# A change to a kernel

A Trainium2 kernel in raw Bass. Each change is traced through the code before it is run; then its result is given, and at the end why.

## The inputs

From the reference program:

~~~python
D_MODEL = 1024
BATCH = 1
SEQ = 128
DEPTH = 2
DEC_BATCH = 1
DEC_SEQ = 128
PAST_LEN = 128
GRID_W = 64
BLOCK = 128
WINDOW = 128
ROPE_BASE = 10000.0
A_HEADS = 8
A_KV_HEADS = 2
A_GROUP = A_HEADS // A_KV_HEADS
A_HEAD_DIM = 64
A_SCALE = A_HEAD_DIM ** -0.5
MLA_HEADS = 8
MLA_Q_RANK = 256
MLA_KV_RANK = 128
MLA_NOPE_DIM = 64
MLA_ROPE_DIM = 32
MLA_V_DIM = 64
MLA_SCALE = (MLA_NOPE_DIM + MLA_ROPE_DIM) ** -0.5
A_Q_W = A_HEADS * A_HEAD_DIM
A_KV_W = A_KV_HEADS * A_HEAD_DIM
AB_SPLITS = (A_Q_W, A_Q_W + A_KV_W, A_Q_W + 2 * A_KV_W,
             A_Q_W + 2 * A_KV_W + MLA_Q_RANK,
             A_Q_W + 2 * A_KV_W + MLA_Q_RANK + MLA_KV_RANK)
AB_IN_W = A_Q_W + 2 * A_KV_W + MLA_Q_RANK + MLA_KV_RANK + MLA_ROPE_DIM
AB_OUT_W = A_Q_W + MLA_HEADS * MLA_V_DIM
S5_WIDTH = D_MODEL
S5_GROUP_CH = 16
S5_GROUPS = S5_WIDTH // S5_GROUP_CH
S5_STATE = 64
N_EXPERTS = 64
TOP_K = 6
EXPERT_FF = 128
SHARED_FF = 128
ROUTED_SCALE = 2.5
N_EVEN = (DEPTH + 1) // 2
LN_EPS = 1e-5
~~~

The reference program's inputs, by name, type and shape:

~~~text
x_prompt: float32 [1, 128, 1024]
x_sample: float32 [1, 128, 1024]
c: float32 [1, 1024]
cache_attn_k: float32 [1, 1, 128, 2, 64]
cache_attn_v: float32 [1, 1, 128, 2, 64]
cache_mla_ckv: float32 [1, 1, 128, 128]
cache_mla_krope: float32 [1, 1, 128, 32]
state_ssm: float32 [1, 1, 2, 2, 64, 64]
c_ctx: float32 [1024]
ada_w: float32 [2, 1024, 6144]
ada_b: float32 [2, 6144]
ln_mix_g: float32 [2, 1024]
ln_mix_b: float32 [2, 1024]
ln_ffn_g: float32 [2, 1024]
ln_ffn_b: float32 [2, 1024]
w_in_ab: float32 [1, 1024, 1184]
attn_sink: float32 [1, 8]
mla_q_norm: float32 [1, 256]
mla_kv_norm: float32 [1, 128]
mla_w_uq: float32 [1, 256, 768]
mla_w_ukv: float32 [1, 128, 1024]
w_out_ab: float32 [1, 1024, 1024]
w_in_c: float32 [1, 1024, 1024]
s5_lam_re: float32 [1, 2, 64, 64]
s5_lam_im: float32 [1, 2, 64, 64]
s5_log_dt: float32 [1, 2, 64]
s5_b_re: float32 [1, 2, 64, 64, 16]
s5_b_im: float32 [1, 2, 64, 64, 16]
s5_c_re: float32 [1, 2, 64, 16, 64]
s5_c_im: float32 [1, 2, 64, 16, 64]
s5_d: float32 [1, 1024]
w_out_c: float32 [1, 1024, 2048]
router_w: float32 [2, 1024, 64]
router_bias: float32 [2, 64]
exp_w_gate: float32 [2, 64, 1024, 128]
exp_w_up: float32 [2, 64, 1024, 128]
exp_w_down: float32 [2, 64, 128, 1024]
sh_w_gate: float32 [2, 1024, 128]
sh_w_up: float32 [2, 1024, 128]
sh_w_down: float32 [2, 128, 1024]
~~~

## The kernel

This version passes the check below. Parts that the changes do not touch are left out, as marked.

~~~python
import math
from contextlib import ExitStack
import numpy as np
import concourse.bass as bass
from concourse import mybir
F32 = mybir.dt.float32
F32R = mybir.dt.float32r
U32 = mybir.dt.uint32
ALU = mybir.AluOpType
ACT = mybir.ActivationFunctionType
AX_X = mybir.AxisListType.X
P = 128
D = 1024
KD = D // P
TOK = 128
REQ = 2
# ... lines 17 to 33 left out
RING = 4
SLOT = 3 * KD * FF
SIDE = 8
# ... lines 37 to 42 left out
NAT = G5 // 4
# ... lines 44 to 107 left out
R_TRI = 0
# ... lines 109 to 114 left out
def gate_up_rows(inputs):
    halves = [np.asarray(inputs[k], dtype=np.float32).reshape(DEPTH, NE, P, D) for k in ("exp_w_gate", "exp_w_up")]
    return np.concatenate(halves, axis=3)
def build(nc, t, outs):
# ... lines 119 to 121 left out
    with top:
        def sb(name, shape, dt=F32, scope=top):
            return scope.enter_context(nc.sbuf_tensor(name, shape, dt))
        layer_sems = []
        def sem(name):
            layer_sems.append(nc.alloc_semaphore(name=name))
            return layer_sems[-1]
        def lasting_sem(name):
            return nc.alloc_semaphore(name=name)
        PS = top.enter_context(nc.psum_tensor("PS", [P, 8, 512], F32))
        table = sb("table", [P, T_W])
        ident = table[:, T_ID:T_ID + P]
        X = sb("X", [P, REQ, D])
        G = sb("G", [P, 2, REQ, D])
        COL = sb("COL", [P, 4, REQ, KD])
        eps = sb("eps", [P, 2])
        raw = [sb(f"raw{i}", [P, SLOT]) for i in range(RING)]
        gate_rows = nc.dram_tensor("gate_rows", [DEPTH, NE, REQ * TOK], F32, kind="Internal").ap()
        ada_rows = nc.dram_tensor("ada_rows", [10, REQ, D], F32, kind="Internal").ap()
# ... lines 141 to 155 left out
            links["act"] += 1
            ins.then_inc(act_link, 1)
            act.wait_ge(act_link, links["act"])
        def dve_step(dve, ins):
            links["dve"] += 1
            ins.then_inc(dve_link, 1)
            dve.wait_ge(dve_link, links["dve"])
        def store(eng, out, in_):
# ... lines 164 to 169 stand in the diff
        part_landed = [sem(f"part_slice_landed{j}") for j in range(SIDE)]
        part_bias_landed, part_used = sem("part_bias_landed"), sem("part_slices_used")
        part_ready, part_stored = sem("part_rows_ready"), sem("part_rows_stored")
        PARTS = [(0, 2), (0, 3), (0, 4), (0, 5), (1, 0), (1, 1), (1, 2), (1, 3), (1, 4), (1, 5)]
        def part_slice(sp, w, k, slot, landed):
            l, part = PARTS[w]
            view = t["ada_w"][l].rearrange("(p k) n -> p k n", k=KD)
            sp.dma_start(slot, view[:, k, part * D:(part + 1) * D]).then_inc(landed, 16)
        def part_bias(sp, w, bias, landed):
            l, part = PARTS[w]
            for r in range(REQ):
                sp.dma_start(bias[r:P:32, :], t["ada_b"][l, part * D:(part + 1) * D].rearrange("(q n) -> q n", q=4)).then_inc(landed, 16)
        def part_product(pe, bank, k, slot, col=0, first=0, last=KD - 1):
            for q in range(4):
                mm = pe.matmul(PS[32 * q:32 * q + 32, bank, col:col + 256], cs[:, k, :], slot[:, q * 256:q * 256 + 256],
                               start=(k == first), stop=(k == last), skip_group_check=True)
            return mm
        def part_rows(dve, w, rows, bank, bias, col=0):
            return dve.scalar_tensor_tensor(rows[:, :], PS[:, bank, col:col + 256], 1.0 if PARTS[w][1] in (1, 4) else 0.0, bias[:, :], ALU.add, ALU.add)
        def part_store(sp, w, rows, stored):
            for r in range(REQ):
                sp.dma_start(ada_rows[w, r].rearrange("(q n) -> q n", q=4), rows[r:P:32, :]).then_inc(stored, 16)
        def part_columns(sp, w, landed):
            s = {0: 0, 1: 1, 3: 2, 4: 3}[PARTS[w][1]]
            for r in range(REQ):
                sp.dma_start(COL[:, s, r, :], ada_rows[w, r].rearrange("(p k) -> p k", k=KD)).then_inc(landed, 16)
        def part_gate(sp, w, landed, tile=None):
            tile = G[:, PARTS[w][1] // 3, :, :] if tile is None else tile
            for r in range(REQ):
                sp.dma_start(tile[:, r, :], ada_rows[w, r:r + 1, :].partition_broadcast(P)).then_inc(landed, 16)
        class Modulate:
            def __init__(self, name, s, scope, columns_ready=None, channel=lambda k: slice(k, D, KD), hl=None):
# ... lines 202 to 217 left out
            def scalar(self, act):
                act.wait_ge(*self.columns_ready)
                for k in range(KD):
                    if k % 4 == 0:
                        act.wait_ge(self.turned, k // 4 + 1)
                    act.activation(self.HT[:, k, 0:TOK], PS[:, k // 4, k % 4 * P:k % 4 * P + P], ACT.Identity,
                                   bias=COL[:, self.s, 0, k:k + 1], scale=COL[:, self.s + 1, 0, k:k + 1]).then_inc(self.mod[0], 1)
                act.wait_ge(self.mod[0], KD)
                act.activation(self.h[:, :, 0:TOK], self.HT[:, :, 0:TOK], ACT.Copy).then_inc(self.hi[0], 1)
# ... lines 227 to 245 left out
        class Norm:
            def __init__(self, name, l, ffn, banks, out_ready, scope, g_ap, b_ap, tmp=None, gb=None, gate=None, small=None):
                self.name, self.l, self.ffn, self.banks, self.out_ready = name, l, ffn, banks, out_ready
                self.gb = sb(name + "_gain_bias", [P, 2, D], F32, scope) if gb is None else gb
                self.gate = G[:, ffn, :, :] if gate is None else gate
                self.tmp = sb(name + "_tmp", [P, REQ, D], F32, scope) if tmp is None else tmp
# ... lines 252 to 264 left out
            def vector(self, dve):
# ... lines 266 to 271 left out
                def summed(r):
                    dve_step(dve, dve.scalar_tensor_tensor(self.tmp[:, r, :], X[:, r, :], ALPHA, self.tmp[:, r, :], ALU.mult, ALU.add,
                                                           accum_out=self.st[:, r, 0:1]))
                    dve.tensor_scalar(self.st[:, r, 1:2], self.st[:, r, 0:1], 1.0 / D, None, ALU.mult).then_inc(self.mean, 1)
                    dve.tensor_scalar(self.st[:, r, 2:3], self.st[:, r, 0:1], -1.0 / D, None, ALU.mult).then_inc(self.mean, 1)
# ... lines 277 to 284 left out
                dve.wait_ge(gate_landed[self.l][self.ffn], 32)
# ... lines 286 to 295 left out
            def scalar(self, act):
                act.wait_ge(s_eps, 1)
                act_step(act, act.activation(self.rs[:, 0, 3:4], eps[:, 0:1], ACT.Sqrt))
                for r in range(REQ):
                    act.wait_ge(self.mean, 2 * r + 2)
                    act.activation(PS[:, self.banks[2 * r]:self.banks[2 * r] + 2, :].rearrange("p b n -> p (b n)"), self.tmp[:, r, :], ACT.Square,
                                   bias=self.st[:, r, 2:3], accum_out=self.mv[:, r, 0:1]).then_inc(self.var, 1)
                    act.wait_ge(self.var, r + 1)
                    act.activation(self.rs[:, r, 0:1], self.mv[:, r, 0:1], ACT.Sqrt, bias=eps[:, 0:1], scale=1.0 / D).then_inc(self.std, 1)
        class Project:
            def __init__(self, name, w, width, count, bank, lh, ll, scope, evac):
                self.name, self.width, self.count, self.bank, self.lh, self.ll, self.evac = name, width, count, bank, lh, ll, evac
                self.view = w.rearrange("(p k) n -> p k n", k=KD)
                self.wh = [sb(f"{name}_wh{i}", [P, KD, width], F32R, scope) for i in range(2)]
                self.wl = [sb(f"{name}_wl{i}", [P, KD, width], F32R, scope) for i in range(2)]
                self.landed = [sem(f"{name}_landed{i}") for i in range(RING)]
                self.hi, self.lo = sem(name + "_high"), sem(name + "_low")
                self.mm = sem(name + "_multiplied")
                self.ready = [sem(f"{name}_out{r}") for r in range(REQ)]
            def raw(self, b):
                return raw[b % RING][:, 0:KD * self.width].rearrange("p (k n) -> p k n", k=KD)
            def load(self, sp, b):
                sp.dma_start(self.raw(b), self.view[:, :, b * self.width:(b + 1) * self.width]).then_inc(self.landed[b % RING], 16)
# ... lines 319 to 323 left out
            def sync(self, sp):
                for b in range(RING, self.count):
                    sp.wait_ge(self.lo, b - RING + 1)
                    self.load(sp, b)
            def high(self, act, b):
                act.wait_ge(self.landed[b % RING], 16 * (b // RING + 1))
                wait(act, self.mm, 2 * (b - 1))
                if b == 0 and self.half_hi:
                    act.activation(self.wh[0][:, 0:KD // 2, :], self.raw(0)[:, 0:KD // 2, :], ACT.Copy).then_inc(self.half_hi, 1)
                    act.activation(self.wh[0][:, KD // 2:, :], self.raw(0)[:, KD // 2:, :], ACT.Copy).then_inc(self.hi, 1)
                    return
                act.activation(self.wh[b % 2][:, :, :], self.raw(b), ACT.Copy).then_inc(self.hi, 1)
# ... lines 336 to 347 left out
            def scalar(self, act, first=0):
                for b in range(first, self.count + 1):
                    if b < self.count:
                        self.high(act, b)
                        self.act_between(act, b)
                    if b and self.evac:
                        act.wait_ge(self.mm, 2 * b - 1)
                        self.evac(act, b - 1, 0).then_inc(self.ready[0], 1)
            def vector(self, dve, first=0):
                for b in range(first, self.count + 1):
                    if b < self.count:
                        self.low(dve, b)
                        self.dve_between(dve, b)
                    if b and self.evac:
                        dve.wait_ge(self.mm, 2 * b)
                        self.evac(dve, b - 1, 1).then_inc(self.ready[1], 1)
# ... lines 364 to 392 left out
        class Turn:
            def __init__(self, name, src, oh, ol):
                self.src, self.oh, self.ol = src, oh, ol
                self.turned, self.hi, self.lo = sem(name + "_turned"), sem(name + "_high"), sem(name + "_low")
# ... lines 397 to 403 left out
            def scalar(self, act):
                for q in range(4):
                    act.wait_ge(self.turned, q + 1)
                    act.activation(self.oh[:, q % 2 * 4:q % 2 * 4 + 4, q // 2 * TOK:q // 2 * TOK + TOK],
                                   PS[:, q, :].rearrange("p (k t) -> p k t", k=4), ACT.Copy).then_inc(self.hi, 1)
            def vector(self, dve):
                for q in range(4):
                    dve.wait_ge(self.hi, q + 1)
                    at = (slice(None), slice(q % 2 * 4, q % 2 * 4 + 4), slice(q // 2 * TOK, q // 2 * TOK + TOK))
                    dve.tensor_tensor(self.ol[at], PS[:, q, :].rearrange("p (k t) -> p k t", k=4), self.oh[at].bitcast(F32),
                                      ALU.subtract).then_inc(self.lo, 1)
        class Attend:
            def __init__(self, name, QT, KT, V, dim, scale, sink, merged, at, bufs):
                self.n, self.QT, self.KT, self.V, self.dim, self.scale, self.sink, self.merged, self.at = \
                    name, QT, KT, V, dim, scale, sink, merged, at
                self.Pb, self.PT = bufs
                self.st = sb(name + "_softmax", [P, 8, REQ, H], F32, mix_scope[0])
                self.scores, self.maxed = sem(name + "_scores"), sem(name + "_negmax")
                self.probs, self.tot, self.es = sem(name + "_probs"), sem(name + "_rowsums"), sem(name + "_sink_exp")
                self.pturn, self.pt = sem(name + "_probs_turned"), [sem(f"{name}_probsT{i}") for i in range(2)]
                self.pv, self.done = sem(name + "_values"), sem(name + "_merged")
# ... lines 425 to 493 left out
            def scalar(self, act):
# ... lines 495 to 504 left out
                for c in (0, 2, 4):
                    act.wait_ge(self.pturn, c + 1)
                    bank = [6, 7, 0, 1, 2, 3][c]
                    act.activation(self.PT[:, 4 * c * P:4 * (c + 1) * P], PS[:, bank, :], ACT.Copy).then_inc(self.pt[0], 1)
        mix_scope = [None]
        s5_spilled = lasting_sem("s5_tables_spilled")
        class S5Tables:
            MU, MU_1, MU2, MU_2, MU4, MU_4, MU3, MU_3, LAM, COEF, Q, LAM4, LAM8, LAM3, LAM5, W1 = range(16)
            DT, SINES, BASE, POWERS, MORE, PACKED, TABLES = 1, 5, 3, 4, 6, 7, 1
            def __init__(self, scope, mod, in0):
# ... lines 515 to 532 left out
            def load(self, sp):
                sp.dma_start(self.par[:, :, :], t["s5_par"]).then_inc(self.landed, 16)
                sp.dma_start(self.x0[:, :, :, :].rearrange("p a i q -> p (a i q)"), t["s5_x0"]).then_inc(self.landed, 16)
            def store(self, sp):
                sp.wait_ge(self.made, self.POWERS)
                sp.dma_start(rows_d.rearrange("p a x -> p (a x)"), self.powers).then_inc(s5_spilled, 16)
                sp.wait_ge(self.spill, self.TABLES)
                sp.dma_start(pf_d, self.pack[:, :, :]).then_inc(s5_spilled, 16)
                sp.dma_start(sc_d, self.sc[:, :]).then_inc(s5_spilled, 16)
                sp.wait_ge(s5_spilled, 48)
# ... lines 543 to 622 left out
            def more(self, dve):
# ... lines 624 to 639 left out
            def tables(self, act):
# ... lines 641 to 644 left out
                act.activation(pk[1][:, :, :, 1, :], pk[1][:, :, :, 0, :], ACT.Copy, scale=-1.0).then_inc(act_link, 1)
# ... lines 646 to 661 left out
                act.activation(pk[1][:, :, :, 0, :], pk[1][:, :, :, 1, :], ACT.Copy).then_inc(self.spill, 1)
# ... lines 663 to 691 left out
        def mixer0(project_in, project_out_holder):
            proj, merged = project_in.proj, project_in.merged
            ring, ring_landed = project_in.ring, project_in.ring_landed
            ckv, kcv, krc, norms, sink = project_in.ckv, project_in.kcv, project_in.krc, project_in.norms, project_in.sink
            landed = project_in.inputs_landed
            with ExitStack() as scope:
# ... lines 698 to 708 left out
                w_landed, w_used = [sem(f"mix0_slice_landed{j}") for j in range(RING)], sem("mix0_slices_used")
# ... lines 710 to 712 left out
                def mix0_slice(sp, k):
                    sp.dma_start(raw[k % RING][:, 0:2 * D], w_view[:, k, 0:2 * D]).then_inc(w_landed[k % RING], 16)
                with nc.Block() as block:
                    @block.sync
                    def _(sp):
# ... lines 718 to 727 left out
                        for k in range(RING, KD):
                            sp.wait_ge(w_used, k - RING + 1)
                            mix0_slice(sp, k)
                            if k == RING:
                                sp.wait_ge(b_zero, 2)
                                for r in range(REQ):
                                    sp.dma_start(bias0[r:P:32, :], t["ada_b"][0, 0:2 * D].rearrange("(q n) -> q n", q=4)).then_inc(b_landed, 16)
                        for j in range(RING):
                            sp.wait_ge(w_used, RING + j + 1)
# ... lines 737 to 753 left out
                    def _(pe):
                        pe.wait_ge(cond_ready, 1)
                        for k in range(KD):
                            pe.wait_ge(w_landed[k % RING], 16 * (k // RING + 1))
# ... lines 758 to 773 left out
                    def _(act):
                        act.wait_ge(c_landed, 32)
                        act.wait_ge(c_zero, 1)
                        act.activation(cs[:, :, 0:REQ], craw[:, :, :].rearrange("p r k -> p k r"), ACT.Silu).then_inc(cond_ready, 1)
                        s5.scalar(act)
                        mod.scalar(act)
                        pr.p.act_between = lambda act, b: s5.tables(act) if b == 3 else None
                        pr.p.scalar(act)
                        act.wait_ge(pr.p.ready[0], pr.p.count)
                    @block.vector
                    def _(dve):
                        dve.memset(cs[:, :, :], 0.0).then_inc(c_zero, 1)
                        dve.memset(bias0[:, :], 0.0).then_inc(b_zero, 1)
                        dve.memset(project_in.bias[:, :], 0.0).then_inc(b_zero, 1)
# ... lines 788 to 803 left out
                    def _(pool):
                        s5.gpsimd(pool)
            with ExitStack() as scope:
# ... lines 807 to 809 left out
                QT = sb("QT", [QK, REQ, H, TOK], F32, scope)
                KT = sb("KT", [QK, H, 3, TOK], F32, scope)
# ... lines 812 to 819 left out
                rows, bias, bias_landed = project_in.rows, project_in.bias, project_in.bias_landed
# ... lines 821 to 831 left out
                proj_v = proj
                atA = Attend("attA", QT, lambda h, s, n: KT[0:HD, h // GRP, s:s + n, :],
                             lambda h, s: (proj[:, s, A_V + h // GRP * HD:A_V + (h // GRP + 1) * HD] if s < 2
                                           else kcv[:, 1, h // GRP * HD:(h // GRP + 1) * HD]),
                             HD, SC_A, sink[:, :], merged, 0, (Pb, PT))
                atM = Attend("attM", QT, lambda h, s, n: KT[0:QK, h, s:s + n, :], lambda h, s: VM[:, s, h, :],
                             QK, SC_M, None, merged, H * HD, (Pb, PT))
                def part(pe, w, bank):
                    for k in range(KD):
                        pe.wait_ge(ring_landed[k], 16 * (w + 1))
                        part_product(pe, bank, k, ring[k]).then_inc(r_used, 1)
                def part_out(dve, w, bank):
                    dve.wait_ge(r_used, SIDE * (w + 1))
                    dve.wait_ge(bias_landed, 32 * (w + 1))
                    wait(dve, r_stored, 32 * w)
                    part_rows(dve, w, rows, bank, bias).then_inc(r_ready, 1)
                def part_next(sp, w):
                    for k in range(SIDE):
                        sp.wait_ge(r_used, SIDE * (w - 1) + k + 1)
                        part_slice(sp, w, k, ring[k], ring_landed[k])
                def part_away(sp, w):
                    sp.wait_ge(r_ready, w + 1)
                    part_store(sp, w, rows, r_stored)
                    if w < 2:
                        part_bias(sp, w + 1, bias, bias_landed)
                    sp.wait_ge(r_stored, 32 * (w + 1))
                    if w == 0:
                        part_gate(sp, w, gate_landed[0][0])
                    else:
                        part_columns(sp, w, ffn0_columns)
                for w, at in ((1, atA), (2, atM)):
                    at.pe_between = lambda pe, w=w: part(pe, w, 1)
                    at.pe_resume = lambda pe, w=w: pe.wait_ge(r_ready, w + 1)
                    at.dve_between = lambda dve, w=w: part_out(dve, w, 1)
# ... lines 866 to 879 left out
                def a_copy(eng, q):
# ... lines 881 to 887 left out
                    if q % 2 == 0:
                        eng.activation(dst, src, ACT.Copy).then_inc(a_t[0], 1)
                    else:
                        eng.tensor_copy(dst, src).then_inc(a_t[1], 1)
                def kv_copy(eng, i):
# ... lines 893 to 896 left out
                    if i % 2 == 0:
                        eng.activation(KM[:, i // 2, hs, 0:NOPE], v[:, :, 0:NOPE], ACT.Copy)
                        eng.activation(VM[:, i // 2, hs, :], v[:, :, NOPE:], ACT.Copy).then_inc(kv_e[0], 1)
# ... lines 900 to 903 left out
                def m_copy(eng, q):
# ... lines 905 to 907 left out
                    if q % 2 == 0:
                        eng.activation(dst, src, ACT.Copy).then_inc(m_t[0], 1)
                    else:
                        eng.tensor_copy(dst, src).then_inc(m_t[1], 1)
                with nc.Block() as block:
                    @block.sync
                    def _(sp):
                        store(sp, k_out[0, 0].rearrange("k h d -> k (h d)"), proj[:, 0, A_K:A_V])
                        store(sp, v_out[0, 0].rearrange("k h d -> k (h d)"), proj[:, 0, A_V:A_CQ])
                        store(sp, kr_out[0, 0], proj[:, 0, A_KR:W_AB])
                        part_next(sp, 1)
                        part_away(sp, 0)
                        sp.wait_ge(rmsed, 4)
                        store(sp, ckv_out[0, 0], ckv[:, 0, :])
                        part_next(sp, 2)
                        part_away(sp, 1)
                        for b in range(1, RING):
# ... lines 925 to 931 stand in the diff
                        for r in range(REQ):
                            act.activation(junk[:, 0:RQ], proj[:, r, A_CQ:A_CKV], ACT.Square, accum_out=rms[:, 0, 2 * r:2 * r + 1]).then_inc(sq, 1)
                            act.wait_ge(sq, 2 * r + 1)
                            act.activation(junk[:, 0:RKV], proj[:, r, A_CKV:A_KR], ACT.Square, accum_out=rms[:, 0, 2 * r + 1:2 * r + 2]).then_inc(sq, 1)
                            act.wait_ge(sq, 2 * r + 2)
                        act.wait_ge(msq, 2)
                        act.activation(rms[:, 2, :], rms[:, 1, :], ACT.Sqrt).then_inc(std, 1)
                        for q in (0, 2, 4):
# ... lines 940 to 942 left out
                        for q in range(2):
                            act.wait_ge(c_turn, q + 1)
                            if q == 0:
                                act.activation(cqT[:, :, :, :], PS[:, 6, :].rearrange("p (k r t) -> p k r t", k=2, r=2), ACT.Copy).then_inc(cT, 1)
                            else:
                                act.activation(ckvT[:, :, :], PS[:, 7, 0:3 * TOK].rearrange("p (s t) -> p s t", s=3), ACT.Copy).then_inc(cT, 1)
                        for i in range(4):
                            act.wait_ge(qm_mm, i + 1)
                            act.activation(QM[:, i // 2, i % 2 * 4:i % 2 * 4 + 4, :], PS[:, i, 0:4 * QK].rearrange("p (h d) -> p h d", h=4),
                                           ACT.Copy).then_inc(qm, 1)
# ... lines 953 to 958 left out
                    @block.vector
                    def _(dve):
                        rotate(dve, proj[:, 1, 0:A_V].rearrange("p (h d) -> p h d", d=HD), H + KV, HD // 4, table[:, T_RA:T_RM]).then_inc(roped, 1)
                        part_out(dve, 0, 7)
                        dve.wait_ge(roped, 1)
                        rotate(dve, proj[:, 1, A_KR:W_AB].unsqueeze(1), 1, ROPE // 4, table[:, T_RM:T_IO]).then_inc(kr_roped, 1)
# ... lines 965 to 970 left out
                        for r in range(REQ):
                            dve.scalar_tensor_tensor(cq[:, r, :], proj[:, r, A_CQ:A_CKV], rms[:, 0, 2 * r:2 * r + 1], norms[:, 0:RQ],
                                                     ALU.mult, ALU.mult).then_inc(rmsed, 1)
                            dve.scalar_tensor_tensor(ckv[:, r, :], proj[:, r, A_CKV:A_KR], rms[:, 0, 2 * r + 1:2 * r + 2], norms[:, RQ:],
                                                     ALU.mult, ALU.mult).then_inc(rmsed, 1)
                        dve.wait_ge(kr_roped, 1)
                        for s in range(3):
                            src = krc[:, :] if s == 2 else proj[:, s, A_KR:W_AB]
# ... lines 979 to 992 left out
                    @block.tensor
                    def _(pe):
# ... lines 995 to 997 left out
                        for q in range(4):
                            for i in range(4):
                                h = q % 2 * 4 + i
                                mm = pe.transpose(PS[0:HD, q, i * P:(i + 1) * P], proj[:, q // 2, h * HD:(h + 1) * HD], ident)
                            mm.then_inc(a_turn, 1)
                        for g in range(KV):
                            for s in range(3):
                                src = kcv[:, 0, g * HD:(g + 1) * HD] if s == 2 else proj[:, s, A_K + g * HD:A_K + (g + 1) * HD]
# ... lines 1006 to 1049 left out
        class In0:
            def __init__(self, scope):
                self.proj = sb("proj", [P, REQ, W_AB], F32, scope)
                self.merged = sb("merged", [P, REQ, D], F32, scope)
# ... lines 1054 to 1056 left out
                self.krc = sb("cache_kr", [P, ROPE], F32, scope)
                self.norms = sb("norm_gains", [P, RQ + RKV], F32, scope)
                self.sink = sb("sink_b", [P, H], F32, scope)
                self.inputs_landed = sem("attn_inputs_landed")
                side = sb("part_slices", [P, SIDE - 2, D], F32, scope)
                self.ring = [side[:, j, :] for j in range(SIDE - 2)] + [G[:, 1, r, :] for r in range(REQ)]
                self.ring_landed = part_landed
                self.bias = sb("part_bias", [P, 256], F32, scope)
                self.rows = sb("part_rows", [P, 256], F32, scope)
# ... lines 1066 to 1071 stand in the diff
            first_own = len(layer_sems)
            with ExitStack() as outer:
                in0 = In0(outer)
                wi = ab_width()
                def evac_in(eng, b, r):
                    src = PS[:, (2 * b + r) % 8, 0:wi]
                    dst = in0.proj[:, r, b * wi:(b + 1) * wi]
                    return eng.activation(dst, src, ACT.Copy) if r == 0 else eng.tensor_copy(dst, src)
                w_in_holder = LateProject("w_in_ab", t["w_in_ab"][0], wi, 4, lambda b, r: PS[:, (2 * b + r) % 8, 0:wi], None, None, evac_in)
                w_in_holder.view = t["w_in_ab"][0].rearrange("(k p) n -> p k n", p=P)
                in0.p = w_in_holder
                in0.alloc = w_in_holder.alloc
                w_out = LateProject("w_out_ab", t["w_out_ab"][0], 256, 4,
                                    lambda b, r: PS[:, 4 + 2 * r + b // 2, b % 2 * 256:b % 2 * 256 + 256], None, None, None)
                mixer0(in0, w_out)
                with ExitStack() as scope:
                    MTh = sb("mergedT_h", [P, KD, REQ * TOK], F32R, scope)
                    MTl = sb("mergedT_l", [P, KD, REQ * TOK], F32R, scope)
# ... lines 1090 to 1113 stand in the diff
                            w_out.vector(dve)
                            norm.vector(dve)
            nc.clear_and_free_semaphores(layer_sems[first_own:])
            del layer_sems[first_own:]
            nc.all_engine_barrier()
        class LateProject(Project):
            def __init__(self, name, w, width, count, bank, lh, ll, evac, landed=None):
                self.name, self.width, self.count, self.bank, self.lh, self.ll, self.evac = name, width, count, bank, lh, ll, evac
                self.view = w.rearrange("(p k) n -> p k n", k=KD)
                self.landed = landed or [sem(f"{name}_landed{i}") for i in range(RING)]
                self.hi, self.lo = sem(name + "_high"), sem(name + "_low")
                self.mm = sem(name + "_multiplied")
                self.ready = [sem(f"{name}_out{r}") for r in range(REQ)]
# ... lines 1127 to 1133 stand in the diff
                self.bias = sb("side_bias", [P, 256], F32, scope)
                self.rows = sb("side_rows", [P, 256], F32, scope)
# ... lines 1136 to 1141 stand in the diff
                    self.load(sp, m)
            def traffic(self, act, i):
                for m in (2 * i, 2 * i + 1):
                    if 0 <= m < N_SIDE * SIDE - RING:
                        act.wait_ge(part_used, SIDE * W_SIDE + m + 1)
                        self.load(act, m + RING)
# ... lines 1148 to 1169 stand in the diff
                dve.wait_ge(part_used, SIDE * W_SIDE + 2 * i)
                if chunk == 0:
                    dve.wait_ge(part_bias_landed, 32 * (w + 1))
                    dve.wait_ge(part_stored, 32 * w)
                    part_rows(dve, w, self.rows, 2, self.bias, 256).then_inc(part_ready, 1)
                else:
# ... lines 1176 to 1185 stand in the diff
            PAIRED = FIRST_F - 2
            def __init__(self, scope, spare):
                mem = G[:, :, :, :].rearrange("p a r d -> p (a r d)")
                at = lambda a, n: mem[:, a:a + n]
                self.TM = at(0, 512)
                self.FT = [at(512 + 1024 * i, 1024) for i in range(2)]
                self.EX = [at(2560 + 512 * u, 512) for u in range(2)]
                self.EI = [at(3584 + 192 * b, 192) for b in range(2)]
# ... lines 1194 to 1211 left out
            def first(self, sp):
                for a in range(2):
                    self.load_e(sp, a)
# ... lines 1215 to 1241 left out
            def away(self, act, i, n):
# ... lines 1243 to 1249 left out
                act.activation(out[:, 2 * h:2 * h + 2, u, :], self.turn_at(h).rearrange("p (q x) -> p q x", q=2), ACT.Copy).then_inc(self.e_out, 1)
# ... lines 1251 to 1313 left out
            def vector(self, dve, i, half):
                if i < NAT:
                    self.into_state(dve, i, half)
                m = self.pair(i)
                if m is not None:
                    self.from_state(dve, 2 * m + half)
# ... lines 1320 to 1330 left out
        class Taps:
            def __init__(self):
                mem = G[:, :, :, :].rearrange("p a r d -> p (a r d)")
                self.centre, self.skip = mem[:, 2560:2816], mem[:, 2816:3072]
                self.landed, self.centre_made, self.stored = sem("s5_centre_landed"), sem("s5_centre_made"), sem("s5_taps_stored")
            def gpsimd(self, pool):
# ... lines 1337 to 1347 left out
                rows = taps[:, :, :, :].rearrange("p s a c -> p s (a c)")
                for q in range(4):
                    kt = kt_d[q].rearrange("t c x -> c t x")
                    pool.dma_start(kt[:, 0:CH, :], rows[32 * q:32 * q + C5, :, :]).then_inc(self.stored, 16)
                    pool.dma_start(kt[:, CH:2 * CH - 1, :], rows[32 * q + C5:32 * q + 2 * C5, 1:CH, :]).then_inc(self.stored, 16)
        class Channels:
            def __init__(self, name, s, HT, columns_ready):
                self.s, self.HT, self.columns_ready = s, HT, columns_ready
                self.turned = sem(name + "_turned")
                self.mod = [sem(f"{name}_modulated{r}") for r in range(REQ)]
# ... lines 1358 to 1364 left out
            def scalar(self, act):
                act.wait_ge(*self.columns_ready)
                for k in range(KD):
                    if k % 4 == 0:
                        act.wait_ge(self.turned, k // 4 + 1)
                    act.activation(self.HT[:, k, 0:TOK], PS[:, k // 4, k % 4 * P:k % 4 * P + P], ACT.Identity,
                                   bias=COL[:, self.s, 0, k:k + 1], scale=COL[:, self.s + 1, 0, k:k + 1]).then_inc(self.mod[0], 1)
            def vector(self, dve):
                dve.wait_ge(*self.columns_ready)
                for k in range(KD):
                    if k % 4 == 0:
                        dve.wait_ge(self.turned, k // 4 + 3)
                    dve.tensor_scalar(self.HT[:, k, TOK:], PS[:, 2 + k // 4, k % 4 * P:k % 4 * P + P],
                                      COL[:, self.s + 1, 1, k:k + 1], COL[:, self.s, 1, k:k + 1], ALU.mult, ALU.add).then_inc(self.mod[1], 1)
        class SparseMoe:
# ... lines 1380 to 1383 left out
            def __init__(self, l):
                self.l = l
                self.up_landed = [sem(f"moe{l}_up_landed{i}") for i in range(3)]
                self.down_landed = [sem(f"moe{l}_down_landed{i}") for i in range(3)]
                self.extra_up_landed = [sem(f"moe{l}_extra_up_landed{i}") for i in range(2)]
                self.extra_down_landed = [sem(f"moe{l}_extra_down_landed{i}") for i in range(2)]
            def expert(self, e):
                return t["exp_gate_up"][self.l, e], t["exp_w_down"][self.l, e]
            def load_up(self, sp, tile, source, landed):
                sp.dma_start(tile[:, 0:2 * D], source).then_inc(landed, 16)
            def load_down(self, sp, tile, source, landed):
                sp.dma_start(tile[:, 2 * D:3 * D], source).then_inc(landed, 16)
# ... lines 1396 to 1403 left out
            def run(self, prefetch, final):
# ... lines 1405 to 1407 left out
                with ExitStack() as scope:
                    ring = raw + [sb(f"{n}tile{q}", [P, SLOT], F32, scope) for q in range(8 if l else 4)]
# ... lines 1410 to 1412 left out
                    if l:
                        shared_at, side, s5 = 10, None, None
                        HT = columns(ring[11][:, 0:2 * D])
                        xg = [columns(G[:, i, :, :].rearrange("p r d -> p (r d)")) for i in range(2)]
                    else:
# ... lines 1418 to 1420 left out
                        HT = columns(spare[:, :])
# ... lines 1422 to 1459 left out
                    rest = (ring[4], ring[5], ring[6]) if l else (spare, xg[0][:, :, :].rearrange("p k t -> p (k t)"), ring[4])
                    gate_rows_of = rows_of(rest[2]) if l else xh[:, :, :, :].bitcast(F32).rearrange("p r k t -> p r (k t)")
                    norm = Norm(f"ln_ffn{l}", l, 1, [4, 5, 6, 7],
                                lambda e, r: e.wait_ge(*((s["combined"], steps) if r else (s["first_request_done"], 1))), scope,
                                t["ln_ffn_g"][l:l + 1, :], t["ln_ffn_b"][l:l + 1, :],
                                tmp=rows_of(rest[0]), gb=rows_of(rest[1]), gate=gate_rows_of, small=route[:, R_TRI:R_TRI + 36])
# ... lines 1466 to 1469 left out
                    with nc.Block() as block:
                        @block.sync
                        def _(sp):
                            sp.dma_start(rw, t["router_w"][l].rearrange("(p k) e -> p k e", k=KD)).then_inc(s["router_landed"], 16)
                            sp.dma_start(rb, t["router_bias"][l:l + 1, :].partition_broadcast(P)).then_inc(s["router_landed"], 16)
                            for a, k in enumerate(("sh_w_gate", "sh_w_up")):
                                sp.dma_start(shared[:, a * D:(a + 1) * D], t[k][l].rearrange("(p k) f -> p (k f)", k=KD)).then_inc(s["shared_up_landed"], 16)
# ... lines 1477 to 1505 left out
                            if side:
                                s5.finish(sp)
                                sp.wait_ge(part_stored, 32 * (W_SIDE + N_SIDE))
                            if final:
                                for r in range(REQ):
                                    sp.wait_ge(norm.done[r], 1)
# ... lines 1512 to 1514 left out
                        def _(pool):
# ... lines 1516 to 1523 left out
                            def rows(i, q, at, table, landed):
# ... lines 1525 to 1537 left out
                        def _(act):
# ... lines 1539 to 1588 left out
                        def _(dve):
# ... lines 1590 to 1684 left out
                        def _(pe):
# ... lines 1686 to 1757 left out
                            for i in range(steps):
# ... lines 1759 to 1814 left out
                                if building(i):
                                    pe.wait_ge(part_ready, W_SIDE + 1 + i)
# ... lines 1817 to 1840 left out
        def run_layer1():
            with ExitStack() as scope:
                w_in = LateProject("w_in_c", t["w_in_c"][0], 256, 4, lambda b, r: PS[:, (2 * b + r) % 8, 0:256], None, None, None, w_in_c_landed)
                w_out = LateProject("w_out_c", t["w_out_c"][0], 256, 8,
# ... lines 1845 to 1852 left out
                V = sb("s5_rows", [P, 2048], F32, scope)
                MF = sb("s5_inside", [P, 2 * 2048], F32, scope)
# ... lines 1855 to 1876 left out
                norm = Norm("ln_mix1", 1, 0, [0, 1, 4, 5], lambda e, r: e.wait_ge(glu, 2 * r + 2), scope, t["ln_mix_g"][1:2, :], t["ln_mix_b"][1:2, :],
                            tmp=MF[:, 2048:4096].rearrange("p (r d) -> p r d", r=REQ), gb=MF[:, 0:2048].rearrange("p (r d) -> p r d", r=2))
# ... lines 1879 to 1915 left out
                with nc.Block() as block:
                    @block.sync
                    def _(sp):
# ... lines 1919 to 1924 left out
                        def rows(b):
# ... lines 1926 to 1958 left out
                        for j in range(RING):
                            sp.wait_ge(w_out.lo, 5 + j)
                            moes[1].load_weights(sp, 0, j)
                    @block.tensor
                    def _(pe):
# ... lines 1964 to 2027 left out
                        w_out.pe_before = lambda pe, b: pe.wait_ge(g_lo, 1) if b == 0 else None
                        w_out.pe_half = lambda pe, b, r: pe.wait_ge(g_lo, 2) if b == 0 and r == 0 else None
                        w_out.tensor(pe)
                    @block.scalar
                    def _(act):
# ... lines 2033 to 2071 left out
                        act.wait_ge(w_out.mm, 16)
# ... lines 2073 to 2078 left out
                    def _(pool):
                        inside_taps.gpsimd(pool)
                    @block.vector
                    def _(dve):
# ... lines 2083 to 2103 left out
                        for j in range(NC5):
                            x = sc[:, 512:768] if j == 0 else X5[:, j % 2, :]
                            A = A5[:, 0, :]
# ... lines 2107 to 2113 left out
                            else:
                                first = A.rearrange("p (a i q r) -> p a i q r", a=NAT, i=2, q=4)[:, :, :, :, 0]
# ... lines 2116 to 2139 left out
        w_in_c_landed = [lasting_sem(f"w_in_c_landed{i}") for i in range(RING)]
        et_prefetched = [lasting_sem(f"s5_et_prefetched{i}") for i in range(RING)]
# ... lines 2142 to 2184 left out
~~~

## The check

Each version is built for the chip and then run in the instruction-level simulator with its race detector on. The run must end, and the outputs must be finite and agree with the reference within bounds. A version can fail by a data race, a semaphore race, a deadlock, NaN or inf, wrong values, a read of memory that it has not written, or a refusal by the build. The simulator fills memory that was never written with NaN and refuses most reads of bytes that still belong to an earlier tile. The race detector takes semaphore waits and drains, with what follows from them, as order. Queue order serves between TensorE's matmuls and transposes, except in the row-tile case below; on another engine it does not order a compute instruction's write after an earlier compute instruction's read, whatever the distance. It also counts as data races, when nothing orders them, two engines on one PSUM bank and 32-partition quadrant, reads included; two matmuls from different row tiles of one tiling mode into one bank and quadrant; and two Pool instructions in which different Q7 cores both read or both write the same 16 partitions, the cores being counted from each operand's start partition. A wait on an engine's compute instruction covers its earlier compute instructions. Most reads of SBUF or PSUM bytes last written under another tensor's name are refused, padding included.

## Change 1, to the kernel above

~~~diff
--- before.py
+++ after.py
@@ -164,6 +164,7 @@
             n_out[0] += 16
             eng.dma_start(out, in_).then_inc(s_out, 16)
         cs = sb("conditioning", [P, KD, 32])
+        late_rows = G[:, 1, 0, 0:512].rearrange("p (n x) -> p n x", n=2)
         cond_ready = lasting_sem("conditioning_ready")
         ffn0_columns, mix1_columns, ffn1_columns = [lasting_sem(n + "_columns_landed") for n in ("ffn0", "mix1", "ffn1")]
         gate_landed = [[lasting_sem(f"gate_{n}{l}_landed") for n in ("mix", "ffn")] for l in range(DEPTH)]
@@ -925,7 +926,9 @@
                             project_out_holder.load(sp, b)
                         sp.wait_ge(kv_mm, 6)
                         project_out_holder.load(sp, 0)
+                        part_next(sp, 3)
                         part_away(sp, 2)
+                        part_bias(sp, 3, bias, bias_landed)
                         sp.wait_ge(s_out, n_out[0])
                     @block.scalar
                     def _(act):
@@ -1066,6 +1069,61 @@
                 self.bias_landed = part_bias_landed
             def alloc(self, scope):
                 pass
+        class EarlyParts:
+            def __init__(self, in0, scope):
+                self.in0 = in0
+                more = sb("part_more_slices", [P, SIDE - REQ, D], F32, scope)
+                self.more = [more[:, j, :] for j in range(SIDE - REQ)] + [in0.proj[:, r, 0:D] for r in range(REQ)]
+                self.bias = sb("part_late_bias", [P, 2, 256], F32, scope)
+                self.zeroed, self.landed = sem("part_late_bias_zeroed"), sem("part_more_landed")
+                self.copied, self.raised = sem("part_rows_copied"), sem("part_bias_raised")
+            def load(self, sp):
+                for k in range(SIDE):
+                    part_slice(sp, 5, k, self.more[k], self.landed)
+                sp.wait_ge(self.zeroed, 2)
+                for n in range(2):
+                    part_bias(sp, 4 + n, self.bias[:, n, :], part_bias_landed)
+                for k in range(SIDE):
+                    sp.wait_ge(part_used, SIDE * 3 + k + 1)
+                    part_slice(sp, 4, k, self.in0.ring[k], part_landed[k])
+            def store(self, sp):
+                sp.wait_ge(part_ready, 4)
+                part_store(sp, 3, self.in0.rows, part_stored)
+                sp.wait_ge(part_stored, 32 * 4)
+                for n in range(2):
+                    sp.wait_ge(part_ready, 5 + n)
+                    part_store(sp, 4 + n, late_rows[:, n, :], part_stored)
+            def first(self, pe):
+                for k in range(KD):
+                    pe.wait_ge(part_landed[k], 16 * 4)
+                    part_product(pe, 7, k, self.in0.ring[k]).then_inc(part_used, 1)
+            def rest(self, pe):
+                for k in range(KD):
+                    pe.wait_ge(part_landed[k], 16 * 5)
+                    part_product(pe, 0, k, self.in0.ring[k]).then_inc(part_used, 1)
+                pe.wait_ge(self.landed, 16 * SIDE)
+                for k in range(KD):
+                    part_product(pe, 1, k, self.more[k]).then_inc(part_used, 1)
+            def vector(self, dve):
+                dve.wait_ge(part_used, SIDE * 4)
+                dve.wait_ge(part_bias_landed, 32 * 4)
+                dve.wait_ge(part_stored, 32 * 3)
+                part_rows(dve, 3, self.in0.rows, 7, self.in0.bias).then_inc(part_ready, 1)
+            def scalar(self, act):
+                for n in range(2):
+                    act.wait_ge(part_used, SIDE * (5 + n))
+                    act.activation(late_rows[:, n, :], PS[:, n, 0:256], ACT.Copy).then_inc(self.copied, 1)
+            def gpsimd(self, pool):
+                for n in range(2):
+                    pool.memset(self.bias[:, n, :], 0.0).then_inc(self.zeroed, 1)
+                pool.wait_ge(part_bias_landed, 32 * 6)
+                pool.tensor_scalar(self.bias[:, 1, :], self.bias[:, 1, :], 1.0, None, ALU.add).then_inc(self.raised, 1)
+                pool.wait_ge(part_ready, 4)
+                for n in range(2):
+                    pool.wait_ge(self.copied, n + 1)
+                    if n:
+                        pool.wait_ge(self.raised, 1)
+                    pool.tensor_tensor(late_rows[:, n, :], late_rows[:, n, :], self.bias[:, n, :], ALU.add).then_inc(part_ready, 1)
         def ab_width():
             return W_AB // 4
         def run_layer0():
@@ -1090,24 +1148,36 @@
                     w_out.lh, w_out.ll = MTh, MTl
                     w_out.alloc(scope)
                     turn = Turn("merged", in0.merged, MTh, MTl)
-                    norm = Norm("ln_mix0", 0, 0, [4, 5, 6, 7], lambda e, r: e.wait_ge(w_out.mm, 8), scope, t["ln_mix_g"][0:1, :], t["ln_mix_b"][0:1, :])
+                    parts = EarlyParts(in0, scope)
+                    w_out.dve_between = lambda dve, b: parts.vector(dve) if b == 0 else None
+                    w_out.pe_before = lambda pe, b: pe.wait_ge(part_ready, 4) if b == 2 else None
+                    norm = Norm("ln_mix0", 0, 0, [4, 5, 6, 7], lambda e, r: e.wait_ge(w_out.mm, 8), scope, t["ln_mix_g"][0:1, :], t["ln_mix_b"][0:1, :],
+                                tmp=in0.merged)
                     with nc.Block() as block:
                         @block.sync
                         def _(sp):
+                            parts.load(sp)
                             norm.sync(sp)
                             for j in range(RING):
                                 sp.wait_ge(w_out.lo, j + 1)
                                 moes[0].load_weights(sp, 0, j)
+                            parts.store(sp)
                         @block.tensor
                         def _(pe):
                             turn.tensor(pe)
+                            parts.first(pe)
                             pe.wait_ge(turn.lo, 4)
                             w_out.tensor(pe)
+                            parts.rest(pe)
                         @block.scalar
                         def _(act):
                             turn.scalar(act)
                             w_out.scalar(act)
                             norm.scalar(act)
+                            parts.scalar(act)
+                        @block.gpsimd
+                        def _(pool):
+                            parts.gpsimd(pool)
                         @block.vector
                         def _(dve):
                             turn.vector(dve)
@@ -1127,7 +1197,7 @@
             def alloc(self, scope):
                 self.wh = [sb(f"{self.name}_wh{i}", [P, KD, self.width], F32R, scope) for i in range(2)]
                 self.wl = [sb(f"{self.name}_wl{i}", [P, KD, self.width], F32R, scope) for i in range(2)]
-        N_SIDE, W_SIDE = 7, 3
+        N_SIDE, W_SIDE, RING_PARTS = 4, 6, 5
         class SideParts:
             def __init__(self, scope):
                 self.ring = sb("side_slices", [P, RING, D], F32, scope)
@@ -1136,6 +1206,9 @@
             def load(self, eng, m):
                 part_slice(eng, W_SIDE + m // SIDE, m % SIDE, self.ring[:, m % RING, :], part_landed[m % RING])
             def first(self, sp):
+                sp.wait_ge(part_stored, 32 * W_SIDE)
+                for w in (4, 5):
+                    part_columns(sp, w, mix1_columns)
                 sp.wait_ge(part_ready, W_SIDE + 1)
                 part_bias(sp, W_SIDE, self.bias, part_bias_landed)
                 for m in range(RING):
@@ -1148,22 +1221,21 @@
                 if i % 4 == 2 and i // 4 + 1 < N_SIDE:
                     act.wait_ge(part_ready, W_SIDE + i)
                     part_bias(act, W_SIDE + i // 4 + 1, self.bias, part_bias_landed)
-                if i % 4 == 0 and i:
+                if i % 4 == 0 and 0 < i <= 4 * N_SIDE:
                     act.wait_ge(part_ready, W_SIDE + 1 + i)
                     part_store(act, W_SIDE + i // 4 - 1, self.rows, part_stored)
-                if i % 4 == 1 and i > 4:
+                if i % 4 == 1 and 4 < i <= 4 * N_SIDE + 1:
                     w = W_SIDE + i // 4 - 1
                     part = PARTS[w][1]
                     if part not in (2, 5):
                         act.wait_ge(part_stored, 32 * (w + 1))
                         part_columns(act, w, mix1_columns if part < 2 else ffn1_columns)
             def gate(self, act, tile):
-                act.wait_ge(part_stored, 32 * (W_SIDE + 1))
-                part_gate(act, W_SIDE, gate_landed[0][1], tile)
+                part_gate(act, 3, gate_landed[0][1], tile)
             def cleared(self, dve):
                 dve.memset(self.bias[:, :], 0.0).then_inc(part_ready, 1)
             def vector(self, dve, i):
-                if i == 0:
+                if i == 0 or i > 4 * N_SIDE:
                     return
                 n, chunk = divmod(i - 1, 4)
                 w = W_SIDE + n
@@ -1176,10 +1248,12 @@
                     dve.wait_ge(part_ready, W_SIDE + i)
                     dve.tensor_tensor(self.rows[:, :], PS[:, 2, 256:512], self.rows[:, :], ALU.add).then_inc(part_ready, 1)
             def tensor(self, pe, i):
+                if i >= 4 * N_SIDE:
+                    return
                 pe.wait_ge(part_ready, W_SIDE + 1 + i)
                 for m in (2 * i, 2 * i + 1):
                     n, y = divmod(m, SIDE)
-                    pe.wait_ge(part_landed[y % RING], 16 * SIDE // RING * n + 16 * (W_SIDE + y // RING + 1))
+                    pe.wait_ge(part_landed[y % RING], 16 * SIDE // RING * n + 16 * (RING_PARTS + y // RING + 1))
                     part_product(pe, 2, y, self.ring[:, y % RING, :], 256, 2 * i % SIDE, 2 * i % SIDE + 1).then_inc(part_used, 1)
         class S5Build:
             FIRST_F = 11
~~~

### Trace

**1. Hunks, in order.**
- `late_rows`: view of `G[:, 1, 0, 0:512]`, two rows of 256.
- Mixer 0 sync: adds `part_next(sp, 3)` and `part_bias(sp, 3, ...)`. Touches the ring, `part_landed`, the bias tile and `part_bias_landed`.
- `EarlyParts`: parts 3, 4 and 5 in PSUM banks 7, 0 and 1. New tiles `more` and `bias`; semaphores `zeroed`, `landed`, `copied`, `raised`; also the shared `part_*` semaphores.
- `run_layer0`: new calls on all engines, a Pool stream, norm `tmp=in0.merged`.
- `SideParts`: `N_SIDE, W_SIDE, RING_PARTS = 4, 6, 5`; two column loads move to `first`; bounds are added; `gate` loses its wait.

**2. Mixer 0, part 3 slices.** `part_next(sp, 3)` waits `r_used` at 17 to 24, then refills `ring[k]`. Part 2 does 8 products, so the last increment is 24. Each `part_landed[k]` goes to 64, the value `first` waits for (`16 * 4`). The aliases of `r_used`, `r_ready` and `r_stored` are left out, but the old base `SIDE * W_SIDE` = 24 fits `part_used`.

**3. Mixer 0, part 3 bias.** `part_away(sp, 2)` waits `r_ready` 3, so DVE has read the part 2 bias before the overwrite. Two DMAs then add 32 to `part_bias_landed`: 96 becomes 128. The next SP line is `sp.wait_ge(s_out, n_out[0])`, which counts only stores. No printed line in that block waits for 128, so both DMAs may be in flight when the block ends.

**4. Does the DVE wait name the part 3 bias?** DVE does `dve.wait_ge(part_bias_landed, 32 * 4)` and then reads `in0.bias` in `part_rows`. In the same block SP runs `load`: eight slices on `self.landed`, then `sp.wait_ge(self.zeroed, 2)`, then
`part_bias(sp, 4 + n, self.bias[:, n, :], part_bias_landed)` for n = 0 and 1.
`zeroed` comes from two Pool memsets that depend on nothing earlier. So four more DMAs, +64, are issued on the same semaphore with no wait for 128.
The value is 96 plus whatever has landed of 32 (part 3), 32 (part 4) and 32 (part 5). With part 3 late and part 4 landed, 128 is reached without `in0.bias` complete.

**5. Does anything order the two sets?** All six are issued by SP, part 3 first. The Trainium skill's DMA page says completion is not FIFO per issuing engine and that a semaphore shared by DMAs in flight can pass early, so issue order does not close it.
SP's earlier waits in `load` are only `zeroed`; the wait on `part_used` 25 comes after the bias loads. A block boundary joins the engines; no printed line makes it wait for outstanding DMAs, and the explicit `s_out` wait at the block's end speaks against that. DVE's other waits, `part_used` 32 and `part_stored` 96, say nothing of the bias. The suspicion stays open: the wait at 128 can be met by different increments.

**6. Other shared counts.**
- `part_landed[k]`: SP issues part 4 only after `part_used` reaches 25+k, that is after PE consumed part 3. Sound.
- `part_stored`: `store` waits 128 before parts 4 and 5; their next waiter asks for the full 192.
- `part_ready`: DVE makes 4, Pool waits 4 and then makes 5 and 6.
- Pool's own `part_bias_landed` wait is 192, the full total, so it is safe.
- `self.landed`: eight slices, one wait at 128.

**7. PSUM.** Turn uses banks 0 to 3, `first` uses bank 7. `w_out` takes 4 and 6 for b = 0, 1, then 5 and 7 for b = 2, 3; `pe_before` at b = 2 waits `part_ready` 4, after DVE's read of bank 7. `rest` uses banks 0 and 1 after `turn.lo` 4, which follows both Turn readers. The norm's Square outputs go to banks 4 to 7. ACT reads bank 0 at `part_used` 40 while PE fills bank 1. No conflict.

**8. `late_rows` against `ring[6]`.** Both lie in `G[:, 1, 0]`. ACT writes at `part_used` 40, when all eight part 4 products, `ring[6]` included, are done. Closed by `act.wait_ge(part_used, SIDE * (5 + n))`. The part 5 slices in `proj` follow the earlier block's readers and the `s_out` wait.

**9. Pool operands and values.** All are SBUF, starting at partition 0, so each core keeps its own partitions. The +1 falls on n = 1, part (1, 1); part (1, 0) gets none. Right.

**10. Norm and space.** `merged` becomes `tmp` after `w_out.mm` 8, past the transposes. The total of space cannot be formed because `T_W` and several tiles are left out.

**11. SideParts counts.** At entry: used 48, ready 6, bias 192, stored 192, landed 80. First product: n=0, y=0 waits 16·6 = 96, the sixth load. Last: n=3, y=7 gives 96 + 16·7 = 208; landed[3] gets 5+8 loads = 208. `cleared` makes ready 7, as `first` expects. Final stored is 32·10. `gate` reads row 3, whose stores SP waited for before the barrier.

**12. A count after the last side step.** The unchanged `pe.wait_ge(part_ready, W_SIDE + 1 + i)` under `building(i)` asks 6+1+i, while the counter now ends at 7+16 = 23. If `building(i)` holds for i above 16, PE would hang. Its definition is left out, so this stays undecided; it would also come later, in the expert layer.

**13. Weighing.** The shared `part_bias_landed` is met first: DVE's wait for 128 in the last block of layer 0 coexists with four other DMAs on that semaphore, and nothing printed orders part 3's bias ahead. The same lack leaves the read of `in0.bias` unordered, but the ambiguous wait is its cause and comes before it. The `building` count is second and unseen. The forecast is a semaphore race.

Verdict before the run: it fails with a semaphore race (chance of passing: 14 in 100).

### Result

The version failed with a semaphore race.

~~~text
SemaphoreRace: DVE (I-1854) waits for semaphore $122 part_bias_landed >= 128, which can be met by SP (I-766) (incremented it to 112), SP (I-767) (incremented it to 128) and also by SP (I-1422) (incremented it to 176), SP (I-1423) (incremented it to 192): on hardware the wait may pass after either.
~~~

## Trying a fix

Step 4 found it. DVE's `part_bias_landed >= 128` counts SP's part 3 bias DMAs (I-766 at 112, I-767 at 128), while SP's unordered part 4 and 5 DMAs, I-1422 and I-1423 among them, raise it to 192. SP must wait for 128 before issuing those.

~~~diff
--- before.py
+++ after.py
@@ -1082,4 +1082,5 @@
                     part_slice(sp, 5, k, self.more[k], self.landed)
                 sp.wait_ge(self.zeroed, 2)
+                sp.wait_ge(part_bias_landed, 32 * 4)
                 for n in range(2):
                     part_bias(sp, 4 + n, self.bias[:, n, :], part_bias_landed)
~~~

SP's new wait puts all four later bias DMAs after the increments to 112 and 128, so only those can meet DVE's wait, and Pool still waits for the full 192. No deadlock follows, since both part 3 DMAs were issued in the previous block. No tile is added. The open risk is step 12: `building(i)` beyond i = 16 would ask `part_ready` for more than 23 and hang, which the first fault may have hidden. Chance of passing: 62 in 100.

The patched version passed the check.

The run confirms that SP's wait for 128 ahead of the four later bias DMAs cures the fault; no chip ran it. It gives up one overlap: those DMAs, and the part 4 slices behind them, wait for part 3's bias. By the same order, the wait should also do in mixer 0, right after `part_bias(sp, 3, bias, bias_landed)` (not run). The hang that the forecast feared from step 12 did not come.

## Why change 1 failed

The rule comes from the message and the Trainium skill's DMA page: DMAs in flight on a shared semaphore can fill each other's count. A later increment is harmless once it is ordered after the wait, or after the increments that the wait counts.

In the earlier kernel `part_away` issued each next bias only after `sp.wait_ge(r_ready, w + 1)`, behind DVE's wait for the previous one. In change 1, `load` issues the bias DMAs of parts 4 and 5 behind neither DVE's wait for 128 nor part 3's increments. A chip could therefore read `in0.bias` before part 3's values land (not run).

The trace in hindsight. The verdict before the run was right. Steps 3 to 5 decided it. Step 4's example has part 4 filling the count; the message names a later pair of increments, by the counts likely part 5's, and both fit. Step 5's reading that the block boundary does not wait for these SP DMAs was inferred from printed lines; the message bears it out. Step 2's link from `r_used` to `part_used`, step 10's reuse and step 12's `building(i)` rested on left-out lines. The message confirms the base of 96. The patched version keeps step 12's wait unchanged and its run ended, so that doubt is no fault there.

To carry over. When a change issues more DMAs on a semaphore that already counts an earlier DMA, and some wait names only the earlier count and not the full total, check that the earlier count has been waited for, on a path ordered before the new issue; otherwise add that wait, or give the new set its own semaphore and rebase later counts.
